# A change to a kernel

A Trainium2 kernel in Tile. Each change is traced through the code before it is run; then its result is given, and at the end why.

## The inputs

From the reference program:

~~~python
D_MODEL = 2048
BATCH = 1
SEQ = 256
DEPTH = 1
DEC_BATCH = 8
DEC_SEQ = 8
PAST_LEN = 2048
PAGE_SIZE = 128
W_A = D_MODEL // 4
N_HEADS_A = 4
CONV_K = 31
W_B = D_MODEL // 4
N_HEADS_B = 4
HEAD_B = W_B // N_HEADS_B
CHUNK = 128
W_C = D_MODEL // 2
SSM_GROUP = 16
N_GROUPS_C = W_C // SSM_GROUP
SSM_STATE = 64
W_MIX = W_A + W_B + W_C
D_IN = 2 * W_A + 2 * W_B + W_C
D_FF = -(-(8 * D_MODEL) // (3 * 256)) * 256
EPS = 1e-6
LOG_DT_MIN = -6.907755
LOG_DT_MAX = -2.302585
kernel_name = "hymba_conv_gmlp_s5_decode_step"
_first_inputs = setup_inputs
_narrow_inputs = setup_inputs
~~~

The reference program's inputs, by name, type and shape:

~~~text
x_prompt: float32 [1, 256, 2048]
x_sample: float32 [8, 8, 2048]
state_conv: float32 [1, 8, 30, 512]
state_ssm_re: float32 [1, 8, 64, 64]
state_ssm_im: float32 [1, 8, 64, 64]
g_mix: float32 [1, 2048]
w_in: float32 [1, 2048, 3072]
conv_w: float32 [1, 31, 512]
conv_b: float32 [1, 512]
ln_a_g: float32 [1, 512]
ln_a_b: float32 [1, 512]
ln_v_g: float32 [1, 512]
ln_v_b: float32 [1, 512]
w_s: float32 [1, 4, 128, 128]
b_s: float32 [1, 4, 128]
a_re: float32 [1, 64, 64]
a_im: float32 [1, 64, 64]
log_dt: float32 [1, 64]
b_re: float32 [1, 64, 64, 16]
b_im: float32 [1, 64, 64, 16]
c_re: float32 [1, 64, 16, 64]
c_im: float32 [1, 64, 16, 64]
d_skip: float32 [1, 64, 16]
w_glu: float32 [1, 64, 16, 32]
b_glu: float32 [1, 64, 32]
w_out: float32 [1, 2048, 2048]
g_ffn: float32 [1, 2048]
w_gu: float32 [1, 2048, 11264]
w_down: float32 [1, 5632, 2048]
g_final: float32 [2048]
~~~

## The kernel

This version passes the check below. Parts that the changes do not touch are left out, as marked.

~~~python
import math
from contextlib import ExitStack
import concourse.bass as bass
import concourse.tile as tile
from concourse import mybir
from concourse.masks import make_identity
F32 = mybir.dt.float32
F32R = mybir.dt.float32r
I32 = mybir.dt.int32
AF = mybir.ActivationFunctionType
ALU = mybir.AluOpType
PSUM = bass.MemoryType.PSUM
NT = 320
NP = 256
KC = 16
EPS = 1e-6
MAGIC = 12582912.0
MULT, ADD, SUB = ALU.mult, ALU.add, ALU.subtract
# ... lines 19 to 28 stand in the diff
        _build(ctx, nc, tc, I, O)
class Vec:
    def __init__(self, v):
        self.v, self.t = v, 0.0
    def _add(self, out, fixed, per):
        n = 1
        for d in out.shape[1:]:
            n *= d
        self.t += fixed + per * n
    def tensor_tensor(self, out, a, b, op):
        self._add(out, 0.068, 0.00104)
        return self.v.tensor_tensor(out, a, b, op=op)
    def scalar_tensor_tensor(self, out, a, s, b, op0, op1):
        self._add(out, 0.129, 0.00104)
        return self.v.scalar_tensor_tensor(out, a, s, b, op0=op0, op1=op1)
    def tensor_scalar(self, out, a, s1, s2, op0, op1=None):
        self._add(out, 0.129, 0.0006)
        if op1 is None:
            return self.v.tensor_scalar(out, a, s1, s2, op0=op0)
        return self.v.tensor_scalar(out, a, s1, s2, op0=op0, op1=op1)
# ... lines 49 to 60 left out
class Wait:
    def __init__(self, n):
        self.n = n
# ... lines 64 to 66 left out
class Side:
    def __init__(self, vec):
        self.vec, self.live, self.now, self.pe = vec, [], 0, 0.0
    def add(self, prio, gen):
        t = Task(prio, gen)
        self.live.append(t)
        self.live.sort(key=lambda x: x.prio)
        return t
# ... lines 75 to 84 left out
    def run(self):
        self.now += 1
        for t in list(self.live):
# ... lines 88 to 90 left out
        while self.vec.t <= self.pe:
# ... lines 92 to 102 left out
    def until(self, cond):
        while not cond():
            self.now += 1
            for t in list(self.live):
                if t.due <= self.now and not t.done:
                    self.step(t)
    def finish(self, t):
        self.until(lambda: t.done)
def _build(ctx, nc, tc, I, O):
    A, G, T = nc.scalar, nc.gpsimd, nc.tensor
    V = Vec(nc.vector)
    side = Side(V)
    wp = ctx.enter_context(tc.tile_pool(name="w", bufs=3))
    ap4 = ctx.enter_context(tc.tile_pool(name="a4", bufs=12))
    kp = ctx.enter_context(tc.tile_pool(name="k", bufs=1))
    dp = ctx.enter_context(tc.tile_pool(name="d", bufs=2, space=bass.MemoryType.DRAM))
    pacc = ctx.enter_context(tc.tile_pool(name="pacc", bufs=3, space=PSUM))
    psm = ctx.enter_context(tc.tile_pool(name="psm", bufs=2, space=PSUM))
    psc = ctx.enter_context(tc.tile_pool(name="psc", bufs=3, space=PSUM))
    mixers = ExitStack()
    mp = mixers.enter_context(tc.tile_pool(name="mix", bufs=1))
    def acc():
        return pacc.tile([128, 512], F32, tag="acc", name="acc")
    def sm():
        return psm.tile([128, 512], F32, tag="sm", name="sm")
    def sc():
        return psc.tile([128, 512], F32, tag="sc", name="sc")
    def a4(dt, name):
        return ap4.tile([128, 4, NT], dt, tag="a4", name=name)
    def tmp(tag, shape=(128, NT), dt=F32, bufs=1):
# ... lines 133 to 140 stand in the diff
        if u < len(units):
            d = units[u]
            d["raw"] = wp.tile([128, d["n"]], F32, tag="raw", name="raw")
# ... lines 144 to 156 stand in the diff
            if n < d["n"]:
                G.tensor_tensor(d["lo"][:, n:], d["raw"][:, n:], d["hi"][:, n:].bitcast(F32), op=SUB)
            for o in halves(u, n):
                V.tensor_tensor(d["lo"][:, o], d["raw"][:, o], d["hi"][:, o].bitcast(F32), op=SUB)
    class Box:
        ps = None
    def tile_units(src, rows, post, need=None, psum=acc):
        n = src.shape[1] // 128
        box = Box()
        def make(u, m):
            def pre():
                if need is not None:
                    need()
                if u == 0:
                    box.ps = psum()
            def mm(hi, lo, a, b):
                r = rows()
                ps = box.ps[:, :NT]
                for j in range(a, b):
                    c = slice(j * 128, j * 128 + 128)
                    T.matmul(ps, hi[:, c], r[u + j][0], start=u + j == 0, stop=False)
                    T.matmul(ps, hi[:, c], r[u + j][1], start=False, stop=False)
                for j in range(a, b):
                    T.matmul(ps, lo[:, j * 128:j * 128 + 128], r[u + j][0], start=False, stop=u + j == n - 1)
            return pre, mm
        out = []
        for u in range(0, n, 8):
            m = min(8, n - u)
            pre, mm = make(u, m)
            out.append((src[:, u * 128:(u + m) * 128], m * 128, mm, m * 0.408, pre,
                        (lambda: post(box.ps[:, :NT])) if u + m == n else None))
        return out
    def add_tile(*a, **k):
        for x in tile_units(*a, **k):
            unit(*x)
# ... lines 192 to 194 left out
    for _ in range(11):
        T.matmul(wps[:, 0:128], zero, zero, start=True, stop=True)
    gcols = kp.tile([128, 3, KC], F32, name="gcols")
    nc.scalar.dma_start(gcols, I["gcols"])
    epst = kp.tile([128, 1], F32, name="epst")
    nc.vector.memset(epst, EPS)
    warm = kp.tile([128, 1], F32, name="warm")
    A.activation(warm, epst, AF.Copy)
    xs = [a4(F32, "x") for _ in range(4)]
    def x_load(q, j, n):
        nc.sync.dma_start(xs[q][:, j:j + n, :], I["xT"][:, 4 * q + j:4 * q + j + n, :])
    prm = tmp("t2", (128, 256))[:, 0:96].rearrange("p (a b) -> p a b", a=3)
# ... lines 207 to 213 stand in the diff
    nhg = tmp("nhg", (128, 4, 1))
    hb = tmp("hb", (128, 4, 1))
    ones128 = kp.tile([128, 128], F32, name="ones128")
    G.memset(ones128, 1.0 / 128)
    ident = kp.tile([128, 128], F32, name="ident")
# ... lines 219 to 226 stand in the diff
        G.memset(b_, 0.0)
        bds.append(b_)
    bbd = tmp("bbd", (128, 2, 4, 2, 16))
    G.memset(bbd, 0.0)
    kpad = tmp("kpad", (128, 7 * 32))
    G.memset(kpad[:, 0:96], 0.0)
    cent = kp.tile([128, 128], F32, name="cent")
    id32 = kp.tile([128, 32], F32, name="id32")
    def inv_sqrt(pool, var, shape, tag, neg, n=1.0):
        big = "is" if shape[1] == NT else "ic"
        r0 = pool.tile(shape, F32, tag=big + "0", name=big + "0")
        A.activation(r0, var, AF.Abs_reciprocal_sqrt, bias=epst[:, 0:1], scale=1.0 / n)
        t = pool.tile(shape, F32, tag=big + "1", name=big + "1")
        A.activation(t, r0, AF.Square, scale=SQH / math.sqrt(n))
        if not neg:
            A.activation(r0, r0, AF.Copy, scale=-1.0)
        yield Wait(2)
        V.scalar_tensor_tensor(t, var, EPS * n, t, op0=ADD, op1=MULT)
        yield "gap"
        r = pool.tile(shape, F32, tag=tag, name=tag) if tag else r0
        V.scalar_tensor_tensor(r, t, 1.5, r0, op0=SUB, op1=MULT)
        yield None
        return r
    E = G
# ... lines 251 to 325 left out
    G.memset(pw[:, 1, 0, :], 0.0)
# ... lines 327 to 349 left out
        V.tensor_tensor(den, ar, ar, op=MULT)
        V.tensor_tensor(d2, ai, ai, op=MULT)
        V.tensor_tensor(den, den, d2, op=ADD)
        V.reciprocal(rd, den)
        V.tensor_tensor(d2, den, rd, op=MULT)
        V.tensor_scalar(d2, d2, -1.0, 2.0, op0=MULT, op1=ADD)
        V.tensor_tensor(rd, rd, d2, op=MULT)
# ... lines 357 to 367 left out
    def bc(x, n=16):
        return x.unsqueeze(len(x.shape)).to_broadcast(list(x.shape) + [n])
    xh, xl = [a4(F32R, "xh") for _ in range(4)], [a4(F32R, "xl") for _ in range(4)]
    hrows = [(xh[k // 4][:, k % 4, :], xl[k // 4][:, k % 4, :]) for k in range(KC)]
    def x_split(q, a=0, b=4):
        for j in range(a, b):
            g = gcols[:, 0, 4 * q + j:4 * q + j + 1]
            A.activation(xh[q][:, j, :], xs[q][:, j, :], AF.Copy, scale=g)
            V.scalar_tensor_tensor(xl[q][:, j, :], xs[q][:, j, :], g, xh[q][:, j, :].bitcast(F32), op0=MULT, op1=SUB)
    def norm_task():
        b, c = tmp("H", (128, 2, 4, NT)), tmp("U", (128, 2, 4, NT))
        sq = [b[:, 0], b[:, 1], c[:, 0], c[:, 1]]
        s = sq[0]
        for i in range(4):
            A.activation(sq[i], xs[i], AF.Square)
            yield Wait(1)
        V.tensor_tensor(s, s, sq[1], op=ADD)
        yield Wait(3)
        V.tensor_tensor(sq[2], sq[2], sq[3], op=ADD)
        yield Wait(3)
        V.tensor_tensor(s, s, sq[2], op=ADD)
# ... lines 389 to 397 left out
        T.matmul(pv[:, :NT], ones128, ssq, start=True, stop=True)
        yield None
        S["rstd"] = yield from inv_sqrt(mp, pv[:, :NT], [128, NT], "rs", False, 16.0)
        pc = sm()
        for b_, o in enumerate((0, 128, 192)):
            T.matmul(pc[:, b_:b_ + 1], ssq[:, o:o + 128], ones128[:, 0:1], start=True, stop=True)
        yield Wait(2)
# ... lines 405 to 415 stand in the diff
            gs = S["gs", h] = tmp("gs", bufs=2)
# ... lines 417 to 482 stand in the diff
        ps = acc if h else sc
        return (tile_units(I["win"][8 + 2 * h], lambda: hrows, post_gate(h), psum=ps),
                tile_units(I["win"][9 + 2 * h], lambda: hrows, post_val(h), psum=ps))
    def post_cu(ct):
        def f(ps):
            side.until(lambda: "rstd" in S)
            if ct == 0:
                S["U"] = tmp("U", (128, 8, 4, 80))
            us, U = tmp("zc", (128, 4, 80), bufs=3), S["U"]
            V.tensor_tensor(us, ps.rearrange("p (q j) -> p j q", j=4),
                            S["rstd"].rearrange("p (q j) -> p j q", j=4), op=MULT)
            if ct % 2 == 0:
                S["du"] = dp.tile([128, 2, 4, 80], F32, tag="du", name="du")
            du = S["du"]
            side.add(0.1, u_layout(ct, us, du))
# ... lines 498 to 508 left out
    def bb_task():
        bb = S["bb"] = tmp("bb", (128, 2, 32, 16))
# ... lines 511 to 513 left out
        for o, x, y, op in ((0, 0, 1, SUB), (1, 1, 0, ADD)):
# ... lines 515 to 518 left out
            V.tensor_tensor(bb[:, o], w1, w2, op=op)
            yield None
        h0 = S["h0"] = tmp("wv", (128, 1536))[:, 0:512].rearrange("p (a b c) -> p a b c", a=2, b=32)
        nc.gpsimd.dma_start(h0, I["h0"])
        side.add(0.6, c_states())
        side.add(0.7, c_mats())
    def powers(E, bd, ct, src, p0, step, tags):
        n, s0 = (3, 0) if step < 0 else (4, 1)
        sl = slice(p0, None if p0 + n * step < 0 else p0 + n * step, step)
        q = slice(4 * ct, 4 * ct + 4)
        def pb(ri):
            return bc(pw[:, ri, sl, q].rearrange("p s q -> p q s"))
        def xb(ri):
            return src[:, ri].unsqueeze(2).to_broadcast([128, 4, n, 16])
        for o, x, y, op in ((0, 0, 1, SUB), (1, 1, 0, ADD)):
# ... lines 534 to 543 left out
            for g in range(2):
                s = slice(64 * g, 64 * g + 64)
                A.activation(bd[s, o, :, s0:s0 + n, g, :], v1[s], AF.Copy)
            yield None
    def power0(bd, src, slot):
        for g in range(2):
            s = slice(64 * g, 64 * g + 64)
            A.activation(bd[s, :, :, slot, g, :], src[s], AF.Copy)
    def cat(x):
        return x.rearrange("p j g c -> p (j g c)")
    def c_raw(ct):
        for k in (ct, ct + 1):
            if k < 8 and ("craw", k) not in S:
                S["craw", k] = tmp("craw", (128, 2, 4, 16), bufs=2)
                nc.gpsimd.dma_start(S["craw", k], I["s5c"][:, :, 4 * k:4 * k + 4, :])
# ... lines 559 to 565 left out
    def c_inputs():
        src = S["src"] = [S["bb"][:, :, 4 * ct:4 * ct + 4, :] for ct in range(8)]
# ... lines 568 to 575 left out
    def c_states():
# ... lines 577 to 581 left out
        for i in range(9):
# ... lines 583 to 602 left out
            if i < 8:
                ps = []
# ... lines 605 to 617 left out
    def recurrence(k):
# ... lines 619 to 650 left out
        if k:
            nc.gpsimd.dma_start(O["nss"], S["F"])
            S["lnv"] = tmp("lnv", (128, 2, 512))
            nc.gpsimd.dma_start(S["lnv"], I["lnv"].partition_broadcast(128))
    S["y"], S["glu"], S["T"], S["pow0"], S["mats"] = 0, 0, 0, 0, {}
    def c_mats():
        bb, m = S["bb"], S.pop("m")
# ... lines 658 to 661 left out
        raw = {}
        def pool():
            while "P" not in S:
                yield Wait(1)
            c_raw(0)
            for t in m[:3]:
                G.memset(t, 0.0)
                yield Wait(1)
            for ct in range(8):
                while S["pow0"] < ct:
                    yield Wait(1)
                raw[ct] = r = c_raw(ct)
                while ct >= 3 and "E" not in S or ct >= 5 and S["y"] < ct - 4:
                    yield Wait(1)
                if ct == 4:
                    while ("h0", 1) not in S:
                        yield Wait(1)
                    t = tmp("wv", (128, 1536))[:, 0:1280]
                    G.memset(t, 0.0)
                    bd[4] = t.rearrange("p (r q s g c) -> p r q s g c", r=2, q=4, s=5, g=2)
                    yield Wait(1)
                G.tensor_scalar(r[:, 1], r[:, 1], -1.0, None, op0=MULT)
                for y in powers(G, bd[ct], ct, r, 1, 1, ("t1", "t2", "g1", "g2") if ct < 5 else ("t1", "t2")):
# ... lines 685 to 687 left out
        side.add(0.69, pool())
        for ct in range(8):
            for g in range(2):
                s = slice(64 * g, 64 * g + 64)
                A.activation(bbd[s, :, :, g, :], bb[s, :, 4 * ct:4 * ct + 4, :], AF.Copy)
            while side.now < S.get(("pow due", ct), 1e9):
                yield Wait(1)
            power0(bd[ct], raw[ct], 0)
            S["pow0"] = ct + 1
            yield Wait(3)
            pr_ = sc()
            for q in range(4):
                for ri in range(2):
                    T.matmul(pr_[32 * q:32 * q + 32, 0:128], bbd[:, ri, q].rearrange("p g c -> p (g c)"),
                             cat(bd[ct][:, ri, q, 0:4]), start=ri == 0, stop=ri == 1, tile_position=(0, 32 * q))
# ... lines 703 to 708 stand in the diff
        A.activation(kpad[:, 128:224], pr_[:, 32:128], AF.Copy)
        yield Wait(3)
        V.scalar_tensor_tensor(kpad[:, 96:128], id32, dsk[:, ct:ct + 1], pr_[:, 0:32], op0=MULT, op1=ADD)
        if ct in (0, 1, 5, 6):
            o = 512 * (ct % 5)
            Tt = two[:, o:o + 512].rearrange("p (a b) -> p a b", a=4)
        else:
            Tt = tmp("Tt", (128, 4, 128)) if ct in (2, 7) else tmp("P", (128, 4, 128), bufs=2)
        dk = dp.tile([128, 224], F32, tag="dk", name="dk")
# ... lines 718 to 726 left out
    def c_out():
        H, U = S["H"], S["U"]
        side.add(0.3, c_glu())
        for i in range(8):
            while side.now < S.get(("mat due", i), 1e9) or i - S["glu"] >= 3 or ("rec", i // 4) not in S:
# ... lines 732 to 734 left out
            for p in range(4):
                o = py[:, 80 * p:80 * p + 80]
                T.matmul(o, cat(bd[:, 0, p, 1:5]), H[:, 0, 4 * i + p, 0:80], start=True, stop=False)
                T.matmul(o, cat(bd[:, 1, p, 1:5]), H[:, 1, 4 * i + p, 0:80], start=False, stop=False)
                T.matmul(o, Tt[:, p, :], U[:, i, p, :], start=False, stop=True)
# ... lines 740 to 742 left out
            A.activation(z, py[:, :NT].rearrange("p (a q) -> p a q", a=4), AF.Gelu_apprx_tanh)
            side.add(0.2, z_layout(i, z))
            yield Wait(2)
    def z_layout(i, z):
        zc = S["zc", i] = tmp("zc", (128, 4, 80), bufs=3)
        dz = dp.tile([128, 4, 80], F32, tag="dz", name="dz")
        yield Wait(2)
        nc.sync.dma_start(dz, z)
        yield Wait(4)
        for p in range(4):
            nc.sync.dma_start(zc[32 * p:32 * p + 32], dz[:, p, :].rearrange("(j g) q -> g j q", j=4))
        S["z due", i] = side.now + 3
    def c_glu():
        crows, half = [], {}
        c_glu_w(0)
        rest = None
        for ct in range(8):
            while side.now < S.get(("z due", ct), 1e9):
# ... lines 761 to 766 left out
            T.matmul(pg[:, :NT], wg[:, 1], zf, start=True, stop=True)
            T.matmul(pa[:, :NT], wg[:, 0], zf, start=True, stop=True)
# ... lines 769 to 772 left out
            A.activation(t2, pg[:, :NT], AF.Tanh, scale=0.5, bias=hbgl[:, ct, 1:2])
            A.activation(t1, pa[:, :NT], AF.Identity, scale=0.5, bias=hbgl[:, ct, 0:1])
# ... lines 775 to 780 left out
            if ct in (0, 4):
                while S["y"] < (4 if ct == 0 else 7):
                    yield Wait(1)
                half = (a4(F32R, "oh"), a4(F32R, "ol")) if ct else [tmp(f"bd{k}", (128, 4, NT), F32R) for k in range(2)]
            h, l = half[0][:, ct % 4, :], half[1][:, ct % 4, :]
            A.activation(h, o, AF.Copy)
            def rest(ct=ct, o=o, h=h, l=l):
                (G if ct < 4 else V).tensor_tensor(l, o, h.bitcast(F32), op=SUB)
            crows.append((h, l))
            yield Wait(2)
# ... lines 791 to 798 stand in the diff
        wst = S["wst"]
        for h in range(4):
            for a, b in ((0, 128), (128, 192)):
                w = wst[:, h, a:b]
                G.affine_select(w, w, pattern=[[1, b - a]], base=a and 64, channel_multiplier=-1,
                                compare_op=ALU.is_ge, fill=0.0)
                yield Wait(1)
    def v_pre(u):
        def f():
            if u == 0:
                S["pv"] = [acc() for _ in range(3)]
            pk = S["pk"] = tmp("gs", (128, NT), F32R, bufs=2)[:, 0:256].rearrange("p (a b) -> p a b", a=2)
            q, k = u // 2, 2 * (u % 2)
            for o, x in ((0, xl), (64, xh)):
                A.activation(pk[:, :, o:o + 64], x[q][:, k:k + 2, NP:], AF.Copy)
        return f
    def v_mm(u):
        def f(hi, lo, a, b):
            for j in range(a // 4, b // 4):
                k = 2 * u + j
                rh, rl = hrows[k]
                c = slice(512 * j, 512 * j + 512)
                for p, o in zip(S["pv"], (0, 128)):
                    T.matmul(p, rh[:, o:o + 128], hi[:, c], start=k == 0, stop=False)
                    T.matmul(p, rl[:, o:o + 128], hi[:, c], start=False, stop=False)
                    T.matmul(p, rh[:, o:o + 128], lo[:, c], start=False, stop=k == 15)
                T.matmul(S["pv"][2], S["pk"][:, j], hi[:, c], start=k == 0, stop=False)
                T.matmul(S["pv"][2], S["pk"][:, j], lo[:, c], start=False, stop=k == 15)
        return f
    def v_post():
        side.until(lambda: S["y"] >= 5)
        vt = S["vt"] = tmp("wv", (128, 3, 512))
        p2 = S["pv"][2]
        A.activation(vt[0:64, 2], p2[0:64], AF.Copy)
        A.activation(vt[64:128, 2], p2[0:64], AF.Copy)
        for b in range(2):
            A.activation(vt[:, b], S["pv"][b], AF.Copy, scale=S["rcol"][:, b:b + 1])
        V.tensor_tensor(vt[64:128, 2], p2[64:128], vt[64:128, 2], op=ADD)
        A.activation(vt[64:128, 2], vt[64:128, 2], AF.Copy, scale=S["rcol"][64:128, 2:3])
# ... lines 838 to 844 stand in the diff
        mv = tmp("mv", (128, 3, 2))
        for b in range(3):
            V.bn_stats(st[:, b], vt[:, b])
            yield None
        for b in range(3):
            V.bn_aggr(mv[:, b], st[:, b])
        rv = yield from inv_sqrt(mp, mv[:, :, 1], [128, 3], "rv", False)
# ... lines 852 to 854 left out
        for i, op in enumerate((MULT, ADD)):
            for b in range(3):
                G.tensor_tensor(vt[:, b], vt[:, b], S["lnv"][:, i], op=op)
                yield Wait(4)
        nc.gpsimd.dma_start(O["ncv"], vt[64:128, 2])
        for h in range(4):
            while ("u", h) not in S:
# ... lines 862 to 864 left out
            c = slice(128 * h, 128 * h + 128)
            T.matmul(px[:, 0:128], vt[:, 0, c], wst[:, h, 0:128], start=True, stop=True)
            T.matmul(px[:, 128:256], vt[:, 1, c], wst[:, h, 0:128], start=True, stop=True)
            T.matmul(px[:, 256:320], vt[:, 2, c], wst[:, h, 128:192], start=True, stop=True)
            side.pe += 0.6
            yield Wait(2)
            b = tmp("gs", bufs=2)
            V.tensor_tensor(b[:, 0:NP].rearrange("p (a b) -> p a b", a=2), px[:, 0:NP].rearrange("p (a b) -> p a b", a=2),
                            S["bs"][:, h, None, 0:128].to_broadcast([128, 2, 128]), op=ADD)
            V.tensor_tensor(b[:, NP:], px[:, NP:NT], S["bs"][:, h, 128:192], op=ADD)
            yield Wait(1)
            G.tensor_tensor(o, o, b, op=MULT)
            yield Wait(3)
# ... lines 878 to 892 stand in the diff
                nc.gpsimd.dma_start(X["xa"][q], I["xT"][:, 4 * q:4 * q + 4, :])
            side.add(6, split_ab())
    def split_ab():
        rows = X["ab"] = [None] * 8
        t = [(a4(F32R, "oh"), a4(F32R, "ol")) for _ in range(2)]
        todo = list(range(8))
        while todo:
# ... lines 900 to 906 left out
            A.activation(h, stage[j], AF.Copy)
            yield Wait(2)
            V.tensor_tensor(l, stage[j], h.bitcast(F32), op=SUB)
            S["of"] -= 1
            rows[j] = (h, l)
            yield None
    def post_oc(m):
        def f(ps):
            V.tensor_tensor(X["row"][m], ps, X["row"][m], op=ADD)
        return f
    later = {}
    def after(n, f):
        later.setdefault(S["unit"] + n, []).append(f)
    Q = {}
    def need_ab():
        if "hh" not in Q:
            side.until(lambda: not side.live)
            mixers.close()
            fp = Q["fp"] = ctx.enter_context(tc.tile_pool(name="ffn", bufs=1))
            Q["hh"] = [fp.tile([128, 4, NT], F32R, tag=f"hh{i}", name=f"hh{i}") for i in range(4)]
            Q["hl"] = [fp.tile([128, 4, NT], F32R, tag=f"hl{i}", name=f"hl{i}") for i in range(4)]
            Q["rows"] = [(Q["hh"][k // 4][:, k % 4, :], Q["hl"][k // 4][:, k % 4, :]) for k in range(KC)]
            Q["ss"] = [fp.tile([128, NT], F32, name="ss2"), fp.tile([128, NT], F32, name="ss3")]
    def post_oab(m):
        def f(ps):
            S.pop("share", None)
            x, fp = X["row"][m], Q["fp"]
            g = gcols[:, 1, m:m + 1]
            h, l = Q["rows"][m]
            q = fp.tile([128, NT], F32, tag="sq", name="sq", bufs=3)
            s = Q["ss"][0]
            V.tensor_tensor(x, ps, x, op=ADD)
            A.activation(h, x, AF.Copy, scale=g)
            A.activation(q, x, AF.Square)
            def rest():
                V.scalar_tensor_tensor(l, x, g, h.bitcast(F32), op0=MULT, op1=SUB)
                if m == 0:
                    G.tensor_copy(s, q)
                else:
                    (V if m == 15 else G).tensor_tensor(s, s, q, op=ADD)
                if m == 15:
                    after(1, total)
            def total():
                Q["pv"] = sm()
                T.matmul(Q["pv"][:, :NT], ones128, s, start=True, stop=True)
            after(1, rest)
        return f
    def rstd2(neg=False):
        if "rstd" not in Q:
            g = inv_sqrt(Q["fp"], Q["pv"][:, :NT], [128, NT], "rs2", neg, 16.0)
            while "rstd" not in Q:
                try:
                    next(g)
                except StopIteration as e:
                    Q["rstd"] = e.value
        return Q["rstd"]
    frows = {}
    def post_g(f):
        def gate(ps):
            gs = Q["g", f] = Q["fp"].tile([128, NT], F32, tag="fg", name="fg", bufs=2)
            V.tensor_tensor(gs, ps, rstd2(), op=MULT)
            A.activation(gs, gs, AF.Silu)
        def fn(ps):
            if f == 0:
                after(1, lambda: gate(ps))
            else:
                gate(ps)
        return fn
    def post_up(f):
        def fn(ps):
            fp = Q["fp"]
            if f % 4 == 0:
                if (f // 4) % 2:
                    Q["cur"] = a4(F32R, "fh"), a4(F32R, "fl")
                else:
                    Q["cur"] = (fp.tile([128, 4, NT], F32R, tag="fh", name="fh", bufs=4),
                                fp.tile([128, 4, NT], F32R, tag="fl", name="fl", bufs=4))
            ub = fp.tile([128, NT], F32, tag="fu", name="fu", bufs=2)
            V.tensor_tensor(ub, ps, Q["rstd"], op=MULT)
            V.tensor_tensor(ub, ub, Q["g", f], op=MULT)
            h, l = Q["cur"][0][:, f % 4, :], Q["cur"][1][:, f % 4, :]
            A.activation(h, ub, AF.Copy)
            V.tensor_tensor(l, ub, h.bitcast(F32), op=SUB)
            frows[f] = (h, l)
        return fn
    def post_d(b, m):
        def fn(ps):
            x, s = X["row"][m], Q["ss"][1]
            V.tensor_tensor(x, ps, x, op=ADD)
            if b < 2:
                return
            q = Q["fp"].tile([128, NT], F32, tag="sq", name="sq", bufs=3)
            A.activation(q, x, AF.Square)
            A.activation(x, x, AF.Copy, scale=gcols[:, 2, m:m + 1])
            if m == 0:
                A.activation(warm, epst, AF.Abs_reciprocal_sqrt)
                G.tensor_copy(s, q)
            elif m < 15:
                G.tensor_tensor(s, s, q, op=ADD)
            else:
                Q["pv"] = sm()
                T.matmul(Q["pv"][:, :NT], ones128, s, start=True, stop=False)
                T.matmul(Q["pv"][:, :NT], ones128, q, start=False, stop=True)
        return fn
    def a_tiles(h):
        for t in a_units(h):
            for x in t:
                unit(*x)
    for part in zip(*a_units(0), *a_units(1)):
        for x in part:
            unit(*x)
# ... lines 1018 to 1023 stand in the diff
            add_tile(I["win"][16 + int(t[1])], lambda: hrows, post_u(int(t[1])))
        else:
            for u in range(8):
                unit(I["wv"][u], 1024, v_mm(u), 3.41, v_pre(u), v_post if u == 7 else None)
    for m in range(16):
        add_tile(I["wout"][m][:, 1024:2048], lambda: S["crows"], post_oc(m), need=need_c)
    for m in range(16):
        add_tile(I["wout"][m][:, 0:1024], lambda: X["ab"], post_oab(m), need=need_ab)
    def gate_up(b):
        for f in range(*FF_BLOCKS[b]):
            add_tile(I["wgu"][f], lambda: Q["rows"], post_g(f))
            add_tile(I["wgu"][44 + f], lambda: Q["rows"], post_up(f))
    def down(b):
        f0, f1 = FF_BLOCKS[b]
        for m in range(16):
            add_tile(I["wdn"][m][:, f0 * 128:f1 * 128], lambda: [frows[f] for f in range(f0, f1)], post_d(b, m))
# ... lines 1040 to 1046 left out
    load(0)
# ... lines 1048 to 1050 left out
    load(1)
    load(2)
    x_split(0, 0, 2)
    split_hi(0)
    split_lo(0)
    x_split(0, 2, 4)
    x_split(1)
    split_hi(1)
# ... lines 1059 to 1065 stand in the diff
        if u >= 10 or "rstd" in S:
            for f in posts:
                f()
            posts = []
        if d["post"]:
            posts.append(d["post"])
        for f in later.pop(u, []):
            f()
        split_lo(u + 1)
        split_hi(u + 2)
        if u in (2, 3):
            x_split(u)
        if u == 0:
            V.tensor_tensor(cent, ident, ones128, op=SUB)
            for p in range(4):
                s = slice(32 * p, 32 * p + 32)
# ... lines 1082 to 1088 stand in the diff
            A.activation(nhg, cv[:, :, 1:2], AF.Copy, scale=-0.5)
            A.activation(hb, cv[:, :, 2:3], AF.Copy, scale=0.5)
        if u == 2:
            side.add(1, norm_task())
        if u == 1:
            rd_params()
        if u == 3:
# ... lines 1096 to 1101 stand in the diff
            side.add(0.8, b_mask())
        if u == 44:
            S["frac"] = 0.25
        if u == 20:
            S["share"] = True
            S["frac"] = 0.5
        if u == 11:
            side.add(0, bb_task())
        if d["pre"]:
# ... lines 1111 to 1119 stand in the diff
    for f in posts:
        f()
    r = rstd2(True)
    def rows(q, a, b):
        return X["xa"][q][:, a:b, :]
    for E, q, a, b in ((G, 3, 0, 2), (G, 3, 2, 4), (V, 0, 0, 1), (V, 0, 1, 4), (V, 1, 0, 4), (V, 2, 0, 3), (V, 2, 3, 4)):
        E.tensor_tensor(rows(q, a, b), rows(q, a, b), r[:, None, :].to_broadcast([128, b - a, NT]), op=MULT)
    for E, q, a, b in ((nc.sync, 0, 0, 1), (nc.scalar, 0, 1, 4), (nc.sync, 3, 0, 2), (nc.scalar, 1, 0, 4),
                       (nc.sync, 3, 2, 4), (nc.scalar, 2, 0, 3), (nc.sync, 2, 3, 4)):
        E.dma_start(O["yT"][:, 4 * q + a:4 * q + b, :], rows(q, a, b))
_OUT = {
    "yT": (128, 16, 320), "ncp": (4, 128, 30), "ncs": (4, 128, 240), "nss": (128, 2, 32, 9), "ncv": (64, 512),
}
def layout(i):
    import numpy as np
    f = {k: np.asarray(v) for k, v in i.items()}
    def tiles(w):
        k, m = w.shape
        return np.ascontiguousarray(w.reshape(k // 128, 128, m // 128, 128).transpose(2, 1, 0, 3)).reshape(m // 128, 128, k)
    a = {}
    x = np.concatenate([f["x_prompt"].reshape(256, 2048), f["x_sample"].reshape(64, 2048)], 0)
    a["xT"] = x.T.reshape(16, 128, 320).transpose(1, 0, 2)
    a["gcols"] = np.stack([f["g_mix"][0], f["g_ffn"][0], f["g_final"]]).reshape(3, 16, 128).transpose(2, 0, 1)
    w = f["w_in"][0]
    t = tiles(w)
    order = list(range(16, 24)) + [x_ for h in range(4) for x_ in (4 + h, h)] + list(range(8, 12))
    a["win"] = t[order]
    a["wv"] = w[:, 1536:2048].reshape(8, 2, 128, 512).transpose(0, 2, 1, 3).reshape(8, 128, 1024)
# ... lines 1148 to 1156 stand in the diff
    ws = f["w_s"][0]
    wst = np.zeros((128, 4, 192), np.float32)
    wst[:, :, 0:128] = ws.transpose(2, 0, 1)
    for s in range(8):
        wst[64 + 8 * s:72 + 8 * s, :, 128 + 8 * s:136 + 8 * s] = ws[:, :8, :8].transpose(2, 0, 1)
    a["wst"] = wst
    def pairs(z):
        z = z.reshape((32, 2, 64) + z.shape[2:])
        return np.moveaxis(z, 0, 2).reshape((128, 32) + z.shape[3:])
    ld = np.broadcast_to(f["log_dt"][0][:, None], (64, 64))
    a["s5p"] = np.stack([pairs(ld), pairs(f["a_re"][0]), pairs(f["a_im"][0])], 1)
    a["s5b"] = np.stack([pairs(f["b_re"][0]), pairs(f["b_im"][0])], 1)
    a["s5c"] = np.stack([pairs(f["c_re"][0].transpose(0, 2, 1)), pairs(f["c_im"][0].transpose(0, 2, 1))], 1)
    a["h0"] = np.stack([pairs(f["state_ssm_re"][0].transpose(1, 2, 0)), pairs(f["state_ssm_im"][0].transpose(1, 2, 0))], 1)
    a["dsk"] = f["d_skip"][0].reshape(8, 128).T
    a["bgl"] = f["b_glu"][0].reshape(8, 8, 2, 16).transpose(1, 3, 0, 2).reshape(128, 8, 2)
    wg = f["w_glu"][0].reshape(8, 8, 16, 2, 16)
    wb = np.zeros((8, 8, 16, 2, 8, 16), np.float32)
    for g in range(8):
        wb[:, g, :, :, g, :] = wg[:, g]
    a["wglu"] = wb.reshape(8, 128, 2, 128)
    return {k: np.ascontiguousarray(v) for k, v in a.items()}
def unlayout(r):
# ... lines 1180 to 1186 stand in the diff
           s[0, 1:].reshape(1, 8, 64, 64), s[1, 1:].reshape(1, 8, 64, 64), r["ncv"].reshape(1, 8, 8, 512))
    return tuple(np.ascontiguousarray(o) for o in out)
def kernel(**inputs):
    import concourse.bacc as bacc
    from concourse.bass_utils import run_bass_kernel_spmd
    nc = bacc.Bacc("TRN2", target_bir_lowering=False, num_devices=1)
    arrays = layout(inputs)
    I = {k: nc.dram_tensor(f"in_{k}", v.shape, F32, kind="ExternalInput").ap() for k, v in arrays.items()}
    O = {k: nc.dram_tensor(f"out_{k}", s, F32, kind="ExternalOutput").ap() for k, s in _OUT.items()}
    with tile.TileContext(nc) as tc:
        build(nc, tc, I, O)
    r = run_bass_kernel_spmd(nc, [{f"in_{k}": v for k, v in arrays.items()}], core_ids=[0])
    return unlayout({k: r.results[0][f"out_{k}"] for k in _OUT})
~~~

## The check

Each version is built for the chip and then run in the instruction-level simulator with its race detector on. The run must end, and the outputs must be finite and agree with the reference within bounds. A version can fail by a data race, a semaphore race, a deadlock, NaN or inf, wrong values, a read of memory that it has not written, or a refusal by the build. The simulator fills memory that was never written with NaN and refuses most reads of bytes that still belong to an earlier tile. Tile gives a tile its slot at its first write; tiles of one tag take their slots in the order in which the code first writes them, while other ready work may be reordered; a deadlock over slots is found when the kernel is built.

## Change 1, to the kernel above

~~~diff
--- before.py
+++ after.py
@@ -19,10 +19,8 @@
 FF_BLOCKS = [(0, 16), (16, 32), (32, 44)]
 SQH = math.sqrt(0.5)
 GAP = 3
-ORDER = "C0 C1 C2 C3 C4 C5 C6 C7 A2 U0 U1 A3 V U2 U3".split()
-def window(ap, off, dims):
-    base = ap[:, 0:1]
-    return bass.AP(tensor=base.tensor, offset=base.offset + off, ap=[list(base.ap[0])] + [list(d) for d in dims])
+ORDER = "C0 C1 K0 C2 C3 K1 C4 C5 C6 C7 A2 U0 U1 K2 A3 V K3 U2 U3".split()
+ZS, ZW, Z4 = 288, 596, 592
 def build(nc, tc, I, O):
     with ExitStack() as ctx:
         ctx.enter_context(tc.manual_schedule())
@@ -133,8 +131,8 @@
         return mp.tile(list(shape), dt, tag=tag, name=tag, bufs=bufs)
     units = []
     S = {}
-    def unit(src, n, mm, cost, pre=None, post=None):
-        units.append(dict(src=src, n=n, mm=mm, cost=cost, pre=pre, post=post))
+    def unit(src, n, mm, cost, pre=None, post=None, whole=False):
+        units.append(dict(src=src, n=n, mm=mm, cost=cost, pre=pre, post=post, whole=whole))
     def halves(u, n):
         return (slice(0, n // 2), slice(n // 2, n)) if u < 5 else (slice(0, n),)
     def load(u):
@@ -144,13 +142,13 @@
             for o in halves(2 * u, d["n"]):
                 nc.sync.dma_start(d["raw"][:, o], d["src"][:, o])
     def split_hi(u):
-        if u < len(units):
+        if u < len(units) and not units[u]["whole"]:
             d = units[u]
             d["hi"] = wp.tile([128, d["n"]], F32R, tag="hi", name="hi")
             for o in halves(u, d["n"]):
                 A.activation(d["hi"][:, o], d["raw"][:, o], AF.Copy)
     def split_lo(u):
-        if u < len(units):
+        if u < len(units) and not units[u]["whole"]:
             d = units[u]
             d["lo"] = wp.tile([128, d["n"]], F32R, tag="lo", name="lo", bufs=2)
             n = int(d["n"] * S["frac"]) if "share" in S else d["n"]
@@ -207,7 +205,6 @@
     nc.gpsimd.dma_start(prm, I["s5p"])
     cv = tmp("cv", (128, 4, 3))
     bgl = tmp("bgl", (128, 8, 2))
-    cw = tmp("cw", (128, 4, 31))
     dsk = tmp("dsk", (128, 8))
     bld = tmp("lnv", (128, 2, 32, 16))
     hbgl = tmp("hbgl", (128, 8, 2))
@@ -219,8 +216,10 @@
     make_identity(nc, ident)
     bds, zpads = [], []
     for i in range(2):
-        b_ = tmp(f"zpad{i}", (128, 30 + NT))
+        b_ = tmp(f"zpad{i}", (128, ZW))
         G.memset(b_[:, 0:30], 0.0)
+        G.memset(b_[:, 286:ZS], 0.0)
+        G.memset(b_[:, ZS + 304:], 0.0)
         zpads.append(b_)
     for i in range(2):
         b_ = tmp(f"bd{i}", (128, 2, 4, 5, 2, 16))
@@ -405,11 +404,6 @@
         S["rcol"] = yield from inv_sqrt(mp, pc[:, 0:3], [128, 3], "rc", False, 16.0)
     stage = [None] * 8
     S["of"] = 0
-    def out_tile():
-        while S["of"] == 6:
-            yield Wait(1)
-        S["of"] += 1
-        return tmp("of", bufs=6)
     def post_gate(h):
         def f(ps):
             side.until(lambda: "rstd" in S)
@@ -417,66 +411,86 @@
             V.tensor_tensor(gs, ps, S["rstd"], op=MULT)
             A.activation(gs, gs, AF.Tanh, scale=0.5)
         return f
+    def samples(row):
+        return row[:, ZS:ZS + 304].rearrange("p (s t) -> p s t", s=8)
     def post_val(h):
         def f(ps):
             side.until(lambda: h < 2 or ("zp", h - 2) in S)
-            z = zpads[h % 2][:, 30:30 + NT]
-            V.scalar_tensor_tensor(z, ps, 0.5, S["rstd"], op0=MULT, op1=MULT)
-            V.scalar_tensor_tensor(z, S["gs", h], 1.0, z, op0=ADD, op1=MULT)
-            side.add(5.5 + 0.1 * h, mix_a(h))
+            row, gs = zpads[h % 2], S["gs", h]
+            V.scalar_tensor_tensor(gs, gs, 1.0, ps, op0=ADD, op1=MULT)
+            V.scalar_tensor_tensor(row[:, 30:286], gs[:, 0:NP], 0.5, S["rstd"][:, 0:NP], op0=MULT, op1=MULT)
+            V.scalar_tensor_tensor(samples(row)[:, :, 30:38], gs[:, NP:].rearrange("p (s t) -> p s t", s=8), 0.5,
+                                   S["rstd"][:, NP:].rearrange("p (s t) -> p s t", s=8), op0=MULT, op1=MULT)
+            side.add(0.3, conv_in(h))
         return f
-    def mix_a(h):
-        while h and ("conv", h - 1) not in S :
-            yield Wait(1)
-        zpad = zpads[h % 2]
-        zp = tmp("zp", (128, 5, 38, 8))
-        nc.sync.dma_start(zp[:, 4, 0:30, :].rearrange("p r s -> p (r s)"), I["sconv"][h])
-        A.activation(zp[:, 0:4], window(zpad, 0, [[8, 4], [1, 38], [32, 8]]), AF.Copy)
-        A.activation(zp[:, 4, 30:38, :], zpad[:, 286:350].rearrange("p (s t) -> p t s", t=8), AF.Copy)
-        nc.sync.dma_start(O["ncp"][h], zpad[:, 256:286])
-        nc.sync.dma_start(O["ncs"][h], zp[:, 4, 8:38, :].rearrange("p r s -> p (r s)"))
+    def state_load(h):
+        nc.sync.dma_start(samples(zpads[h % 2])[:, :, 0:30], I["sconv"][h].rearrange("p (s t) -> p s t", s=8))
+    def conv_in(h):
+        row = zpads[h % 2]
+        dz = dp.tile([128, ZW], F32, tag="zr", name="zr")
+        yield Wait(2)
+        nc.sync.dma_start(dz, row)
+        nc.gpsimd.dma_start(O["ncp"][h], row[:, 256:286])
+        nc.gpsimd.dma_start(O["ncs"][h].rearrange("p (s t) -> p s t", s=8), samples(row)[:, :, 8:38])
         S["zp", h] = True
         yield Wait(4)
-        ac = [tmp("ac0", (128, 5, 64)), tmp("ac1", (128, 5, 64))]
-        for k in range(31):
-            src = zp[:, :, k:k + 8, :].rearrange("p i r s -> p i (r s)")
-            w = cw[:, h, k:k + 1]
-            if k == 0:
-                V.tensor_scalar(ac[0], src, w, cv[:, h, 0:1], op0=MULT, op1=ADD)
-            elif k == 1:
-                V.tensor_scalar(ac[1], src, w, None, op0=MULT)
-            else:
-                V.scalar_tensor_tensor(ac[k % 2], src, w, ac[k % 2], op0=MULT, op1=ADD)
-            yield None
-        f = [a.rearrange("p i r -> p (i r)") for a in ac]
-        V.tensor_tensor(f[0], f[0], f[1], op=ADD)
-        yield Wait(2)
+        z4 = S["z4", h] = tmp("z4", (128, 4, Z4))
+        base = dz[0:1, 0:1]
+        for g in range(4):
+            nc.sync.dma_start(z4[:, g], bass.AP(tensor=base.tensor, offset=base.offset + 32 * g * ZW,
+                                                ap=[[1, 4], [ZW, 32], [1, Z4]]))
+        if h < 2:
+            yield Wait(1)
+            state_load(h + 2)
+    def k_pre(h):
+        def f():
+            side.until(lambda: ("z4", h) in S)
+            S["k", h] = acc()
+        return f
+    def k_mm(h):
+        def f(w, i):
+            ps, z4 = S["k", h], S["z4", h]
+            o, n = (0, NP) if i < 3 else (NP, 64)
+            taps = ((0, 1, 2), (3, 4, 5), (6, 7), range(8))[i]
+            for j in taps:
+                for g in range(4):
+                    c = slice(32 * g, 32 * g + 32)
+                    if i < 3:
+                        x = z4[:, g, 4 * j:4 * j + NP]
+                    else:
+                        x = z4[:, g, ZS:ZS + 304].rearrange("p (s t) -> p s t", s=8)[:, :, 4 * j:4 * j + 8]
+                    T.matmul(ps[c, o:o + n], w[:, 32 * (8 * g + j):32 * (8 * g + j) + 32], x,
+                             start=j == 0, stop=j == 7, tile_position=(0, 32 * g))
+        return f
+    def k_post(h):
+        def fn():
+            side.until(lambda: S["of"] < 7)
+            S["of"] += 1
+            f = tmp("of", bufs=7)
+            A.activation(f, S["k", h][:, :NT], AF.Identity, bias=cv[:, h, 0:1])
+            side.add(0.9, mix_a(h, f))
+        return fn
+    def mix_a(h, f):
         while h and ("tail", h - 1) not in S:
             yield Wait(1)
+        yield Wait(2)
         yc = sm()
-        T.matmul(yc[:, :NT], cent, f[0], start=True, stop=True)
+        T.matmul(yc[:, :NT], cent, f, start=True, stop=True)
         side.pe += 0.53
-        S["conv", h] = True
-        side.add(3, mix_a_tail(h, yc))
-    def mix_a_tail(h, yc):
-        sq = tmp("sqa")
-        A.activation(sq, yc[:, :NT], AF.Square)
+        side.add(3, mix_a_tail(h, yc, f))
+    def mix_a_tail(h, yc, o):
+        A.activation(o, yc[:, :NT], AF.Square)
         yield Wait(2)
         var = sm()
-        T.matmul(var[:, :NT], ones128, sq, start=True, stop=True)
+        T.matmul(var[:, :NT], ones128, o, start=True, stop=True)
         side.pe += 0.53
         yield Wait(2)
         r = yield from inv_sqrt(mp, var[:, :NT], [128, NT], None, True)
         V.tensor_tensor(r, yc[:, :NT], r, op=MULT)
-        t = tmp("sqa")
-        A.activation(t, r, AF.Tanh, scale=nhg[:, h, :], bias=hb[:, h, :])
+        A.activation(o, r, AF.Tanh, scale=nhg[:, h, :], bias=hb[:, h, :])
         A.activation(r, r, AF.Identity, scale=nhg[:, h, :], bias=hb[:, h, :])
         yield Wait(2)
-        V.scalar_tensor_tensor(t, t, 1.0, r, op0=ADD, op1=MULT)
-        o = yield from out_tile()
-        A.activation(o[:, 0:NP].rearrange("p (s i r) -> p i r s", s=8, i=4),
-                     t[:, 0:NP].rearrange("p (i r s) -> p i r s", i=4, r=8), AF.Copy)
-        A.activation(o[:, NP:].rearrange("p (s t) -> p t s", s=8), t[:, NP:].rearrange("p (t s) -> p t s", t=8), AF.Copy)
+        V.scalar_tensor_tensor(o, o, 1.0, r, op0=ADD, op1=MULT)
         S["tail", h] = True
         stage[h] = o
     def a_units(h):
@@ -703,6 +717,8 @@
             side.pe += 0.6
             side.add(0.4, mat_t(ct, pr_, bd[ct], two))
             yield Wait(2)
+        bs = S["bs"] = tmp("bb", (128, 4, 192))
+        nc.sync.dma_start(bs, I["bs"].partition_broadcast(128))
     def mat_t(ct, pr_, bd, two):
         while ct and ("kpad", ct - 1) not in S:
             yield Wait(1)
@@ -791,8 +807,6 @@
         rest()
         S["crows"] = crows
     def b_load():
-        bs = S["bs"] = tmp("bs", (128, 4, 192))
-        nc.sync.dma_start(bs, I["bs"].partition_broadcast(128))
         wst = S["wst"] = tmp("wst", (128, 4, 192))
         nc.sync.dma_start(wst, I["wst"])
     def b_mask():
@@ -838,7 +852,7 @@
         S["b"] = side.add(2.5, b_task())
     def b_task():
         yield Wait(2)
-        while "lnv" not in S:
+        while "lnv" not in S or "bs" not in S:
             yield Wait(1)
         vt = S["vt"]
         st = tmp("st", (128, 3, 6))
@@ -878,15 +892,19 @@
             stage[4 + h] = o
     def post_u(h):
         def f(ps):
-            side.until(lambda: S["of"] < 6)
+            if h == 3:
+                need_x()
+            side.until(lambda: S["of"] < 7)
             S["of"] += 1
-            o = S["u", h] = tmp("of", bufs=6)
+            o = S["u", h] = tmp("of", bufs=7)
             V.tensor_tensor(o, ps, S["rstd"], op=MULT)
         return f
     X = {}
     def need_c():
+        side.until(lambda: "crows" in S)
+        need_x()
+    def need_x():
         if "xa" not in X:
-            side.until(lambda: "crows" in S)
             X["xa"] = [a4(F32, "xa") for _ in range(4)]
             X["row"] = [X["xa"][k // 4][:, k % 4, :] for k in range(KC)]
             for q in range(4):
@@ -1018,6 +1036,9 @@
     for t in ORDER:
         if t[0] == "A":
             a_tiles(int(t[1]))
+        elif t[0] == "K":
+            h = int(t[1])
+            unit(I["cwd"][h], 1024, k_mm(h), 5.1, k_pre(h), k_post(h), whole=True)
         elif t[0] == "C":
             add_tile(I["win"][int(t[1])], lambda: hrows, post_cu(int(t[1])))
         elif t[0] == "U":
@@ -1059,7 +1080,8 @@
     posts = []
     V.t = 0.0
     for u, d in enumerate(units):
-        load(u + 3)
+        if not d["whole"]:
+            load(u + 3)
         if u < 2:
             x_load(u + 2, 0, 4)
         S["unit"] = u
@@ -1082,7 +1104,7 @@
                 A.activation(id32[s, :], ident[s, s], AF.Copy)
             A.activation(gcols[:, 2], gcols[:, 2], AF.Copy, scale=-1.0)
         if u == 1:
-            for t, n in ((cv, "cv"), (bgl, "bgl"), (dsk, "dsk"), (cw, "cw")):
+            for t, n in ((cv, "cv"), (bgl, "bgl"), (dsk, "dsk")):
                 nc.sync.dma_start(t, I[n])
         if u == 4:
             A.activation(hbgl, bgl, AF.Copy, scale=0.5)
@@ -1096,6 +1118,8 @@
             k_params()
         if u == 2:
             nc.sync.dma_start(bld, I["s5b"])
+            state_load(0)
+            state_load(1)
         if u == 16:
             b_load()
         if u == 45:
@@ -1111,9 +1135,14 @@
             d["pre"]()
         n = d["n"] // 128
         for i in range(4):
-            d["mm"](d["hi"], d["lo"], n * i // 4, n * i // 4 + n // 4)
+            if d["whole"]:
+                d["mm"](d["raw"], i)
+            else:
+                d["mm"](d["hi"], d["lo"], n * i // 4, n * i // 4 + n // 4)
             side.pe += d["cost"] / 4
             side.run()
+        if d["whole"]:
+            load(u + 3)
         for k in ("raw", "hi", "lo", "mm", "pre", "post"):
             d[k] = None
     del Q["rstd"]
@@ -1148,9 +1177,14 @@
     a["wout"] = tiles(f["w_out"][0])
     a["wgu"] = tiles(f["w_gu"][0])
     a["wdn"] = tiles(f["w_down"][0])
-    a["cw"] = f["conv_w"][0].reshape(31, 4, 128).transpose(2, 1, 0)
+    cw = np.zeros((32, 512), np.float32)
+    cw[:31] = f["conv_w"][0]
+    cwd = np.zeros((4, 4, 32, 4, 8, 32), np.float32)
+    for c in range(32):
+        cwd[:, :, c, :, :, c] = cw.reshape(8, 4, 4, 4, 32)[..., c].transpose(2, 1, 3, 0)
+    a["cwd"] = cwd.reshape(4, 128, 1024)
     a["cv"] = np.stack([f["conv_b"][0], f["ln_a_g"][0], f["ln_a_b"][0]]).reshape(3, 4, 128).transpose(2, 1, 0)
-    a["sconv"] = f["state_conv"][0].reshape(8, 30, 4, 128).transpose(2, 3, 1, 0).reshape(4, 128, 240)
+    a["sconv"] = f["state_conv"][0].reshape(8, 30, 4, 128).transpose(2, 3, 0, 1).reshape(4, 128, 240)
     a["lnv"] = np.stack([f["ln_v_g"][0], f["ln_v_b"][0]])
     bs = f["b_s"][0]
     a["bs"] = np.concatenate([bs, np.tile(bs[:, :8], (1, 8))], 1)
@@ -1180,7 +1214,7 @@
     import numpy as np
     y = r["yT"].transpose(2, 1, 0).reshape(320, 2048)
     ncp = r["ncp"].transpose(2, 0, 1).reshape(1, 1, 30, 512)
-    ncs = r["ncs"].reshape(4, 128, 30, 8).transpose(3, 2, 0, 1).reshape(1, 8, 30, 512)
+    ncs = r["ncs"].reshape(4, 128, 8, 30).transpose(2, 3, 0, 1).reshape(1, 8, 30, 512)
     s = r["nss"].reshape(2, 64, 2, 32, 9).transpose(2, 4, 3, 0, 1).reshape(2, 9, 64, 64)
     out = (y[:256].reshape(1, 256, 2048), y[256:].reshape(8, 8, 2048), ncp,
            s[0, 0].reshape(1, 1, 64, 64), s[1, 0].reshape(1, 1, 64, 64), ncs,
~~~

### Trace

1. The diff in order.
 - `ORDER` gains K0–K3; `window` goes; ZS=288, ZW=596, Z4=592 arrive.
 - `unit` gains `whole`; `split_hi` and `split_lo` skip such units.
 - `cw` goes; `zpad0/1` grow to 596 columns with two more memsets each.
 - `out_tile` goes; `post_val` writes a padded row; `conv_in` stages it through DRAM tag `zr` into `z4`; `k_pre/k_mm/k_post` convolve on TensorE in `acc`; `mix_a` and its tail work in place in `of`.
 - `bs` moves to tag `bb` at the end of `c_mats`; `b_task` waits for it.
 - `of` goes from 6 to 7 buffers; `need_x` is split from `need_c`.
 - The main loop defers `load(u + 3)` for K units; `state_load` is issued at u=2; `cwd`, `sconv` and `ncs` layouts change.

2. Are all 596 row columns written before `nc.sync.dma_start(dz, row)`? Columns 0:30, 286:288 and 592:596 come from the G memsets. Columns 30:286 come from `post_val`. The samples region is 288 + 8·38 = 592: slots 0:30 of each sample by `state_load`, slots 30:38 by `post_val`. For h=0,1 the loads are issued at u=2; for h=2,3 inside `conv_in(h - 2)`, before A2 and A3 are reached. No byte is left unwritten.

3. Staging addresses. The source pattern `[[1, 4], [ZW, 32], [1, Z4]]` gives partition 32d+c the row of channel 32g+c shifted by d. The greatest column is 3+591 = 594, inside 596. So z4[32d+c, g, x] = row[32g+c, x+d]. The repeated elements are on the source, a DRAM tile, where the Trainium skill's DMA page permits a repeat; the destination names each element once. Partition steps in later dims concern SBUF operands, and `z4[:, g]` keeps its partitions in dim 0.

4. Weights. `cw.reshape(8, 4, 4, 4, 32)` is (j, d, h, g, c); the transpose (2,1,3,0) is (h, d, g, j), which fits `cwd[:, :, c, :, :, c]`. Flattened, partition is 32d+c and column 256g+32j+c'. The kernel takes `32 * (8 * g + j)`: the same. Tap 4j+d reads row[t+4j+d], as a causal convolution with 30 columns in front needs. Tap 31 has weight 0; its reads hit column 286 (zero), the next sample's first value (finite), or column 592 (zero). The last slice 28:36 stays within 38.

5. PSUM flags. Prompt: j=0 in quarter 0 starts, j=7 in quarter 2 stops. Quarter 3 then starts at columns 256:320 in the same bank and quadrant. Does that `first_mm` spoil the prompt sum? The Trainium skill's PSUM page says it clears bits over the whole bank in that quadrant, not data, and the prompt group has already ended. The four g groups sit in four quadrants, each with its own start. Output partitions 32g:32g+32 match `tile_position=(0, 32 * g)`. Operands are F32 on both sides, 256 and 64 columns, within a bank. The sample's moving operand is [128,8,8] against a [32,64] output: the same 64 elements.

6. Raw buffers. `raw` has 3 slots. For an ordinary unit, raw[u] was last read by the splits before iteration u, so `load(u + 3)` may lead. For K0 (u=12: A0/A1 take 0–7, C0 8–9, C1 10–11) the matmuls read `d["raw"]`, and load(15) follows them. At u=13, load(16) precedes `split_hi(15)`, whose data was requested at the end of u=12. Order is kept. At K, `d["n"] // 128` = 8, and i runs 0..3 over the tap tuples.

7. `z4` has one buffer. Is z4(1) first written before K0 reads z4(0)? The posts for h=0 and h=1 run by u=10, so both `conv_in` tasks reach their `z4` DMAs around u=11. The sync DMA of z4(1) must therefore wait for K0's matmuls, which are written later. Does K0 need anything behind it on the sync queue? K0's raw was loaded at u=9, z4(0)'s four DMAs come first, and units 10 and 11 were loaded at u=7 and 8. Its acc slot needs C0's evacuation, a V multiply into fresh `zc`. So K0 runs, z4(0) is released and the queue moves. No printed cycle. z4(2) follows A2, after K1; z4(3) follows A3, after K2. The one overlap resolves forwards.

8. `acc` has 3 buffers. K0 takes C0's slot, evacuated by the post at u=10. V takes three after A3's posts. K3's pre runs after `v_post` in the same iteration. Posts always precede `d["pre"]()`, so each release is written before the claim.

9. `of`: K0, K1, U0, U1, K2, K3, U2 make seven; U3 is the eighth. `post_u(3)` calls `need_x()` first, which adds `split_ab`, then waits for `S["of"] < 7`. `split_ab` decrements after taking a finished stage; stage 0 needs only the K0 chain. Its `oh/ol` tiles and `xa` can take the a4 slots of xh and xl, whose last matmul readers (U3) are already written when the post runs. The wait can be met.

10. `bs` in tag `bb`: 768 floats fit the 1024-float slot. Old readers: `c_mats` activations through ct=7 precede the write. `c_states` also reads bb, but ct=4 in `pool` waits on `("h0", 1)`, whose writer is in left-out lines. `b_task` now waits for `"bs" in S`, so its `S["bs"]` read has a writer. `c_mats` needs only y ≥ 3 for ct=7, not `b_task`.

11. `mix_a` in place: `cent` matmul reads `f`, then Square overwrites it, then ones128 reads, then Tanh. These are tracked tile accesses. sm holds yc and var, two slots, serialised over h by `("tail", h - 1)`. Some other sm claims stand in left-out lines.

12. Values. (gs+1)·ps, times 0.5·rstd, equals the former gate product. Results are now in natural column order, so the removed permutations are not needed. `ncp` is row[256:286]; `ncs` takes slots 8:38 as (s, t), and `unlayout` reads (4,128,8,30) with transpose (2,3,0,1). `sconv` becomes (h, p, s, t). All agree. `cv` is loaded at u=1, before its bias use.

13. Space: removed zp 6080, ac 2560, sqa 1280, cw 496, bs 3072 = 13488 bytes; added z4 9472, zpads 1968, of 1280 = 12720. The total shrinks.

14. Weighing. No printed line yields a certain fault. The riskiest access is z4(1)'s DMA ahead of K0; it closes because K0's inputs all precede it on the sync queue. Residual doubt lies in left-out sm users and builder shape checks. The forecast is that the version passes.

Verdict before the run: it passes the check (chance of passing: 75 in 100).

### Result

The version passed the check. It also gave the right result on a Trainium2 chip.

## Why change 1 passed

A near version deadlocked:

~~~text
DeadlockException: Deadlock detected!
Tile acc_3191 (needed by I-3210, InstMatmult from kernel.py::842) is waiting for a slot of tag 'acc' (without tag= or offset=, a tile's tag is its name) of pool 'pacc' (bufs=3); all of that tag's slots are held by acc_2586, acc_3189, acc_3190.
Tile t1_3275 (needed by I-3277, InstTensorTensor from kernel.py::553) is waiting for a slot of tag 't1' (without tag= or offset=, a tile's tag is its name) of pool 'mix' (bufs=1); all of that tag's slots are held by t1_3199.
[cut]
~~~

From that version to this one:

~~~diff
--- before.py
+++ after.py
@@ -405,9 +405,4 @@
     stage = [None] * 8
     S["of"] = 0
-    def out_tile():
-        while S["of"] == 7:
-            yield Wait(1)
-        S["of"] += 1
-        return tmp("of", bufs=7)
     def post_gate(h):
         def f(ps):
@@ -469,12 +464,14 @@
         return f
     def k_post(h):
-        def f():
-            side.add(0.9, mix_a(h))
-        return f
-    def mix_a(h):
+        def fn():
+            side.until(lambda: S["of"] < 7)
+            S["of"] += 1
+            f = tmp("of", bufs=7)
+            A.activation(f, S["k", h][:, :NT], AF.Identity, bias=cv[:, h, 0:1])
+            side.add(0.9, mix_a(h, f))
+        return fn
+    def mix_a(h, f):
         while h and ("tail", h - 1) not in S:
             yield Wait(1)
-        f = yield from out_tile()
-        A.activation(f, S["k", h][:, :NT], AF.Identity, bias=cv[:, h, 0:1])
         yield Wait(2)
         yc = sm()
~~~

The place that could break is `pacc`, with three slots, because V claims all three at once: `S["pv"] = [acc() for _ in range(3)]`. The safe order is that every K accumulator claimed before V has its reader written before that point. Here `k_post` issues `A.activation(f, S["k", h][:, :NT], AF.Identity, bias=cv[:, h, 0:1])` itself. The main loop runs `posts` in the next iteration, ahead of `d["pre"]()`, so K2's tile is released by code that precedes V's first matmul.

In the near version `k_post` only called `side.add(0.9, mix_a(h))`. The same activation sat in `mix_a`, behind `("tail", h - 1)` and `out_tile()`. Its message has `acc_3191`, needed by an `InstMatmult`, waiting while `acc_2586`, `acc_3189` and `acc_3190` hold the tag. By the hunk offsets, line 842 of that version is the `T.matmul(S["pv"][2], S["pk"][:, j], hi[:, c]` line of `v_mm`, so the last two and the waiting tile are V's trio. `acc_2586` is likely K2's: K3 comes after V, and a stalled K1 would have kept K2 stalled too, holding two slots. The reader that would free it was then written after the V matmul that waits. The `t1_3275` line is likely downstream. The rule is in the message: a tile waits for a slot while all of its tag's slots are held.

The trace in hindsight. The forecast was right. Step 8 decided it: "Posts always precede `d["pre"]()`, so each release is written before the claim." It did not quote `k_post`'s activation, and step 14 ranked `z4(1)` first instead.

Steps 7 and 8 have a false detail: "Its acc slot needs C0's evacuation" and "K0 takes C0's slot". Among the printed claims K0 is the fifth `acc` tile, after A1's two, C0 and C1, so three slots need two releases, and A1's two posts supply them.

The totals in step 13 recount correctly: 13488 removed, 12720 added. Steps 10 and 11 rested partly on left-out lines. The result settles the doubts about those `bb` and `sm` users and about builder shape checks.

To carry over. When a matmul group's PSUM tile is read only in a deferred task, check that the read is written before later code claims every slot of that tag; here V claims all three `acc` slots.
